# FFN: a third directly computed column pair, Strassen operand combinations built step by step between the direct pairs, and new slots for the scaled inputs and raw weights

A Trainium2 kernel in Tile, reviewed for correctness before it was run.

## The reference

~~~python
import math
import jax, jax.numpy as jnp
from jax import lax
import numpy as np
D_MODEL = 1024
BATCH = 1
SEQ = 512
DEPTH = 2
N_MIXERS = 2
N_CONV = (DEPTH + 1) // 2
N_ATTN = DEPTH // 2
CONV_WIDTH = 31
N_HEADS = 8
HEAD_DIM = D_MODEL // (2 * N_HEADS)
V_DIM = 2 * HEAD_DIM
Q_BLOCK = 128
NUM_BUCKETS = 32
MAX_EXACT = NUM_BUCKETS // 2
MAX_DISTANCE = 128
D_FF = int(math.ceil(8 * D_MODEL / 3 / 256) * 256)
PLE_DIM = 256
EPS = 1e-6
kernel_name = "hybrid_conformer_diffattn_trunk"
def rms_norm(x, g):
    xf = x.astype(jnp.float32)
    y = xf * lax.rsqrt(jnp.mean(xf * xf, axis=-1, keepdims=True) + EPS)
    return (y * g.astype(jnp.float32)).astype(x.dtype)
def layer_norm(x, g, b):
    xf = x.astype(jnp.float32)
    mu = jnp.mean(xf, axis=-1, keepdims=True)
    xc = xf - mu
    var = jnp.mean(xc * xc, axis=-1, keepdims=True)
    y = xc * lax.rsqrt(var + EPS) * g.astype(jnp.float32) + b.astype(jnp.float32)
    return y.astype(x.dtype)
def conformer_conv(x, w_pw1, b_pw1, dw_w, dw_b, ln_g, ln_b, w_pw2, b_pw2):
    a = x @ w_pw1 + b_pw1
    u = a[..., :D_MODEL] * jax.nn.sigmoid(a[..., D_MODEL:])
    u = lax.conv_general_dilated(
        u, dw_w[:, None, :].astype(u.dtype), window_strides=(1,),
        padding=[(CONV_WIDTH - 1, 0)],
        dimension_numbers=("NWC", "WIO", "NWC"),
        feature_group_count=D_MODEL) + dw_b
    u = jax.nn.silu(layer_norm(u, ln_g, ln_b))
    return u @ w_pw2 + b_pw2
def t5_bucket(dist):
    n = jnp.maximum(dist, 0)
    is_small = n < MAX_EXACT
    nf = jnp.maximum(n, 1).astype(jnp.float32)
    large = MAX_EXACT + (jnp.log(nf / MAX_EXACT) / math.log(MAX_DISTANCE / MAX_EXACT)
                         * (NUM_BUCKETS - MAX_EXACT)).astype(jnp.int32)
    large = jnp.minimum(large, NUM_BUCKETS - 1)
    return jnp.where(is_small, n, large)
def diff_attention(x, w_qkv, q_g, k_g, lq1, lk1, lq2, lk2, sub_g, w_o, rel_bias, lambda_init):
    B, S, _ = x.shape
    qkv = x @ w_qkv
    q, k, v = jnp.split(qkv, 3, axis=-1)
    q = rms_norm(q.reshape(B, S, N_HEADS, 2, HEAD_DIM), q_g) * (HEAD_DIM ** -0.5)
    k = rms_norm(k.reshape(B, S, N_HEADS, 2, HEAD_DIM), k_g)
    v = v.reshape(B, S, N_HEADS, V_DIM)
    q = jnp.transpose(q, (0, 2, 3, 1, 4))
    k = jnp.transpose(k, (0, 2, 3, 1, 4))
    v = jnp.transpose(v, (0, 2, 1, 3))
    lam = (jnp.exp(jnp.sum(lq1.astype(jnp.float32) * lk1.astype(jnp.float32)))
           - jnp.exp(jnp.sum(lq2.astype(jnp.float32) * lk2.astype(jnp.float32)))
           + lambda_init)
    n_blk = S // Q_BLOCK
    qb = jnp.moveaxis(q.reshape(B, N_HEADS, 2, n_blk, Q_BLOCK, HEAD_DIM), 3, 0)
    k_pos = jnp.arange(S, dtype=jnp.int32)
    def block(args):
        q_blk, bi = args
        q_pos = bi * Q_BLOCK + jnp.arange(Q_BLOCK, dtype=jnp.int32)
        dist = q_pos[:, None] - k_pos[None, :]
        bias = jnp.transpose(rel_bias[t5_bucket(dist)], (2, 0, 1)).astype(jnp.float32)
        logits = jnp.einsum('bhcqd,bhckd->bhcqk', q_blk, k).astype(jnp.float32)
        logits = logits + bias[None, :, None]
        logits = jnp.where(dist >= 0, logits, -jnp.inf)
        probs = jax.nn.softmax(logits, axis=-1)
        w = probs[:, :, 0] - lam * probs[:, :, 1]
        return jnp.einsum('bhqk,bhkd->bhqd', w.astype(v.dtype), v)
    outs = lax.map(block, (qb, jnp.arange(n_blk, dtype=jnp.int32)))
    o = jnp.transpose(outs, (1, 0, 3, 2, 4)).reshape(B, S, N_HEADS, V_DIM)
    o = rms_norm(o, sub_g) * (1.0 - lambda_init)
    return o.reshape(B, S, N_HEADS * V_DIM) @ w_o
def swiglu(x, w_gate, w_up, w_down):
    return (jax.nn.silu(x @ w_gate) * (x @ w_up)) @ w_down
def setup_inputs(seed: int = 0) -> dict:
    key = jax.random.key(seed)
    ks = iter(jax.random.split(key, 64))
    f32 = jnp.float32
    def nrm(shape, scale):
        return jax.random.normal(next(ks), shape, f32) * scale
    def gain(shape):
        return 1.0 + nrm(shape, 0.05)
    D = D_MODEL
    return {
        "x": nrm((BATCH, SEQ, D), 1.0),
        "p": nrm((DEPTH, BATCH, SEQ, PLE_DIM), 1.0),
        "conv_norm_g": gain((N_CONV, D)),
        "conv_w_pw1": nrm((N_CONV, D, 2 * D), D ** -0.5),
        "conv_b_pw1": nrm((N_CONV, 2 * D), 0.02),
        "conv_dw_w": nrm((N_CONV, CONV_WIDTH, D), CONV_WIDTH ** -0.5),
        "conv_dw_b": nrm((N_CONV, D), 0.02),
        "conv_ln_g": gain((N_CONV, D)),
        "conv_ln_b": nrm((N_CONV, D), 0.02),
        "conv_w_pw2": nrm((N_CONV, D, D), D ** -0.5),
        "conv_b_pw2": nrm((N_CONV, D), 0.02),
        "attn_norm_g": gain((N_ATTN, D)),
        "attn_w_qkv": nrm((N_ATTN, D, 3 * D), D ** -0.5),
        "attn_q_norm_g": gain((N_ATTN, HEAD_DIM)),
        "attn_k_norm_g": gain((N_ATTN, HEAD_DIM)),
        "attn_lambda_q1": nrm((N_ATTN, HEAD_DIM), 0.1),
        "attn_lambda_k1": nrm((N_ATTN, HEAD_DIM), 0.1),
        "attn_lambda_q2": nrm((N_ATTN, HEAD_DIM), 0.1),
        "attn_lambda_k2": nrm((N_ATTN, HEAD_DIM), 0.1),
        "attn_sub_norm_g": gain((N_ATTN, V_DIM)),
        "attn_w_o": nrm((N_ATTN, D, D), D ** -0.5),
        "rel_bias": nrm((NUM_BUCKETS, N_HEADS), 0.5),
        "ffn_norm_g": gain((DEPTH, D)),
        "ffn_w_gate": nrm((DEPTH, D, D_FF), D ** -0.5),
        "ffn_w_up": nrm((DEPTH, D, D_FF), D ** -0.5),
        "ffn_w_down": nrm((DEPTH, D_FF, D), D_FF ** -0.5),
        "ple_norm_g": gain((DEPTH, D)),
        "ple_w_gate": nrm((DEPTH, D, D), D ** -0.5),
        "ple_w_proj": nrm((DEPTH, PLE_DIM, D), PLE_DIM ** -0.5),
    }
def reference(x, p, conv_norm_g, conv_w_pw1, conv_b_pw1, conv_dw_w, conv_dw_b, conv_ln_g,
              conv_ln_b, conv_w_pw2, conv_b_pw2, attn_norm_g, attn_w_qkv, attn_q_norm_g,
              attn_k_norm_g, attn_lambda_q1, attn_lambda_k1, attn_lambda_q2, attn_lambda_k2,
              attn_sub_norm_g, attn_w_o, rel_bias, ffn_norm_g, ffn_w_gate, ffn_w_up, ffn_w_down,
              ple_norm_g, ple_w_gate, ple_w_proj):
    h = x
    for i in range(DEPTH):
        j = i // N_MIXERS
        if i % N_MIXERS == 0:
            u = rms_norm(h, conv_norm_g[j])
            h = h + conformer_conv(u, conv_w_pw1[j], conv_b_pw1[j], conv_dw_w[j], conv_dw_b[j],
                                   conv_ln_g[j], conv_ln_b[j], conv_w_pw2[j], conv_b_pw2[j])
        else:
            lambda_init = 0.8 - 0.6 * math.exp(-0.3 * i)
            u = rms_norm(h, attn_norm_g[j])
            h = h + diff_attention(u, attn_w_qkv[j], attn_q_norm_g[j], attn_k_norm_g[j],
                                   attn_lambda_q1[j], attn_lambda_k1[j], attn_lambda_q2[j],
                                   attn_lambda_k2[j], attn_sub_norm_g[j], attn_w_o[j],
                                   rel_bias, lambda_init)
        u = rms_norm(h, ffn_norm_g[i])
        h = h + swiglu(u, ffn_w_gate[i], ffn_w_up[i], ffn_w_down[i])
        gate = jax.nn.sigmoid(rms_norm(h, ple_norm_g[i]) @ ple_w_gate[i])
        h = h + gate * (p[i] @ ple_w_proj[i])
    return h
_drawn_inputs = setup_inputs
def setup_inputs(seed=0):
    import zlib
    import numpy as np
    out = dict(_drawn_inputs(seed))
    spreads = {}
    factors = {'conv_b_pw1': 3.077,
     'conv_ln_b': 3.371,
     'attn_q_norm_g': 3.123,
     'attn_k_norm_g': 3.233,
     'attn_lambda_k1': 2.939,
     'attn_lambda_k2': 4.573,
     'attn_sub_norm_g': 2.749,
     'ple_norm_g': 5.69}
    for name, (base, spread) in spreads.items():
        noise = np.random.default_rng([zlib.crc32(name.encode()), seed]).standard_normal(out[name].shape)
        drawn = base * np.exp(spread * noise) if base else spread * noise
        out[name] = __import__('jax').numpy.asarray(drawn.astype(out[name].dtype))
    for name, factor in factors.items():
        out[name] = (out[name] * factor).astype(out[name].dtype)
    return out
~~~

## The kernel before

This version passed the check below.

Parts that the change does not touch are left out, as marked.

~~~python
import math
from functools import partial
from contextlib import ExitStack, nullcontext
import numpy as np
import concourse.bass as bass
import concourse.tile as tile
from concourse import mybir
from concourse._compat import with_exitstack
from concourse.masks import make_identity
F32 = mybir.dt.float32
F32R = mybir.dt.float32r
AF = mybir.ActivationFunctionType
ALU = mybir.AluOpType
AX = mybir.AxisListType
PSUM = bass.MemoryType.PSUM
DRAM = bass.MemoryType.DRAM
P = 128
S = 512
D = 1024
NC = D // P
NH = 8
DH = 64
KW = 31
DFF = 2816
FC = DFF // P
PARTS = [(0, 8), (8, 8), (16, 6)]
EPS = 1e-6
LAMBDA_INIT = 0.8 - 0.6 * math.exp(-0.3 * 1)
NEG = -1.0e30
RW = 640
VEC = {}
_at = 0
for _n, _c in (
    ("conv_g", 8), ("b_pw1", 16), ("dw_b", 8), ("ln_g", 8), ("ln_b", 8), ("b_pw2", 8),
    ("attn_g", 8), ("ffn_g0", 8), ("ffn_g1", 8), ("ple_g0", 8), ("ple_g1", 8),
    ("sub_g", 1), ("q_g", 1), ("k_g", 1),
):
    VEC[_n] = (_at, _c)
    _at += _c
NV = _at
SHIFT = 1
WARM = 9
ALONE = (7,)
CUTS = 2
PE_TAPS = (0, 0, 0, 0, 0, 0, 0, 8)
POOL_TAPS = (10, 0, 11, 0, 11, 0, 0, 8)
PHASED = (1, 3, 5, 6)
NPH = 4
FG = P // NPH
LAGS = (KW + NPH - 2) // NPH + 1
LEAD = LAGS - 1
TAPS = []
for _c in range(NC):
    if _c in PHASED:
        TAPS += [(_c, g, m) for g in range(NPH) for m in (0, 4)] + [(_c, None, LAGS - 1)]
    else:
        TAPS += [(_c, j) for j in range(0, PE_TAPS[_c], 4)]
KDUP = "G"
HALVES = slice(0, DH), slice(DH, P)
LT = 2
LA = 3
SQ_ACT = True
PACK = True
E1 = True
GLO = 1
H2 = S // 2
LATE = {1: [(f"A{i}", 1, 2) for i in (0, 1, 2, 3)], 6: [(f"A{i}", 1, 2) for i in (4, 5, 6, 7)], 7: [(f"A{i}", 1, 2) for i in (8, 9, 10, 11)]}
WT = [("wth", 2, 2), ("wth", 2, 2), ("wtl", 2, 2), ("wtl", 2, 2)]
SPACE = (
    ({3: [("C0", 2, 4)] * 2, 4: [("C1", 2, 4)] * 2, 2: [("C2", 2, 4)] * 2, 5: WT, **LATE}, "C5", ("C3", "C3")),
    ({3: [("C0", 2, 4)] * 2, 4: [("C1", 2, 4)] * 2, 2: [(f"D{i}", 1, 2) for i in (0, 1, 4, 5)], 5: WT, **LATE}, "C5", ("C2", "C3")),
)
PLAIN = ((0, 0), (0, 1))
QKV = (("q", 0, (0, 0, 0, 0)), ("v", 0, (0, 1, 1, 0)), ("q", 1, (1, 1, 2, 2)), ("q", 2, (0, 1, 2, 0)), ("v", 1, (1, 2, 2, 2)), ("q", 3, (0, 2, 0, 1)))
@with_exitstack
def trunk(ctx, tc, xT, pT, wts, diag, dww, vec, rel, onehot, lamv, out):
    nc = tc.nc
    V, A, G, T = nc.vector, nc.scalar, nc.gpsimd, nc.tensor
    pool = ctx.enter_context(tc.tile_pool(name="sb", bufs=1))
    psum = ctx.enter_context(tc.tile_pool(name="ps", bufs=1, space=PSUM))
    dram = ctx.enter_context(tc.tile_pool(name="dr", bufs=1, space=DRAM))
    uid = [0]
    def sb(shape, tag, bufs, dt=F32):
        uid[0] += 1
        return pool.tile(shape, dt, tag=tag, name=f"{tag}_{uid[0]}", bufs=bufs)
    def ps(tag, bufs, shape=(P, S)):
        uid[0] += 1
        return psum.tile(list(shape), F32, tag=tag, name=f"{tag}_{uid[0]}", bufs=bufs)
    mm = lambda: ps("mm", 4)
    sc = lambda: ps("sc", 2)
    tp = lambda: ps("tp", 2)
    wk = lambda dt=F32, shape=(P, S): sb(list(shape), "wk", 4, dt)
    big = lambda dt=F32, shape=(P, S): sb(list(shape), "big", 5, dt)
    f = lambda ap: ap.bitcast(F32)
    vt = sb([P, 480], "vec", 1)[:, :NV]
    nc.scalar.dma_start(vt, vec)
    def col(name, i=0):
        a, _ = VEC[name]
        return vt[:, a + i : a + i + 1]
    ident = sb([P, P], "ident", 1)
    make_identity(nc, ident)
    ones_r = sb([P, P], "ones", 1, F32R)
    ones = f(ones_r)
    mhalf = sb([P, 2 * P], "mhalf", 1)[:, :8]
    V.memset(mhalf, -0.5)
    t = wk()[:, 0:P]
    V.memset(t, 1.0)
    V.tensor_copy(ones_r, t)
    t = tp()
    for k in range(WARM):
        T.matmul(t[:, 0:P], ident, ones, start=True, stop=True)
    wnext = [0]
    loaded = [None]
    def weight(n=1024, pieces=1, between=(), eng=V, after=None):
        i = wnext[0]
        wnext[0] += 1
        raw = sb([P, 1024], "wraw", 2)
        hi = sb([P, 1024], "whi", 4, F32R)
        lo = sb([P, 1024], "wlo", 4, F32R)
        for k in range(pieces):
            cut = slice(k * n // pieces, (k + 1) * n // pieces)
            loaded[0] = nc.sync.dma_start(raw[:, cut], wts[i, :, cut])
            if k < len(between):
                between[k]()
            A.copy(hi[:, cut], raw[:, cut])
            with tc.issue_after(after.ins) if after else nullcontext():
                eng.tensor_tensor(lo[:, cut], raw[:, cut], f(hi[:, cut]), ALU.subtract)
        return hi, lo
    def mm3(acc, a, b, first, last):
        (ah, al), (bh, bl) = a, b
        T.matmul(acc, al, bh, start=first, stop=False)
        T.matmul(acc, ah, bl, start=False, stop=False)
        return T.matmul(acc, ah, bh, start=False, stop=last)
    def wpart(w, k):
        return tuple(t[:, k * P : (k + 1) * P] for t in w)
    def both(t):
        return t[:, 0], t[:, 1]
    h = [sb([P, S], f"h{c}", 1) for c in range(NC)]
    def split_scaled(src, scale, hi, lo):
        A.activation(hi, src, AF.Copy, scale=scale)
        V.scalar_tensor_tensor(lo, src, scale, f(hi), ALU.mult, ALU.subtract)
    class Norm:
        def __init__(self, g, acc_engine=None):
            self.g, self.u, self.acc = g, [], sb([P, S], "acc", 1)
            self.eng = acc_engine or G
        def chunk(self, c):
            hi = sb([P, S], f"A{2 * c}", 1, F32R)
            lo = sb([P, S], f"A{2 * c + 1}", 1, F32R)
            split_scaled(h[c], col(self.g, c), hi, lo)
            self.u.append((hi, lo))
            if c == 0:
                A.activation(self.acc, h[c], AF.Square)
            else:
                sq = wk()
                self.square = A.activation(sq, h[c], AF.Square)
                self.last = self.eng.tensor_tensor(self.acc, self.acc, sq, ALU.add)
        def columns(self):
            t = tp()
            for b in range(4):
                T.matmul(t[:, b : b + 1], self.acc[:, b * P : (b + 1) * P], ones[:, 0:1], start=True, stop=True)
            return rsqrt_cols(t[:, 0:4], 4, 1.0 / D)
        def diagonal(self):
            self.dg = diagonal(self.columns())
        def rows(self):
            r = sb([P, S], "rb", 1)
            A.copy(r, spread(self.dg))
            return r
    last_v = [None]
    last_pow = [None]
    def rsqrt_cols(src, n, inv):
        v = sb([P, P // 2], "v8", 2)[:, :8]
        last_v[0] = V.tensor_scalar(v[:, :n], src, inv, EPS, ALU.mult, ALU.add)
        r = sb([P, P // 2], "r8", 2)[:, :8]
        last_pow[0] = G.tensor_tensor(r[:, :n], v[:, :n], mhalf[:, :n], ALU.pow)
        return r[:, :n]
    def diagonal(r):
        dg = wk()
        V.tensor_tensor(
            dg.rearrange("p (b t) -> p b t", b=4),
            ident.unsqueeze(1).to_broadcast([P, 4, P]),
            r.unsqueeze(2).to_broadcast([P, 4, P]),
            ALU.mult,
        )
        return dg
    def spread(dg):
        t = tp()
        T.matmul(t, ones, dg, start=True, stop=True)
        return t
    norm = Norm("conv_g")
    def load(c):
        return lambda: nc.sync.dma_start(h[c], xT[c])
    w0 = weight(pieces=2, between=(load(0),))
    norm.chunk(0)
    w1 = weight(pieces=2, between=(load(1), load(2)))
    pair_loads = [loaded[0]]
    pairs = [(w1, w0)]
    for c in range(3, NC):
        load(c)()
    dwt = sb([P, NC * KW], "C4", 2)
    nc.sync.dma_start(dwt, dww)
    for c in range(1, NC):
        norm.chunk(c)
    def pfeatures(layer, parts):
        for k, (hi, lo) in enumerate(parts):
            raw = sb([P, 1024], "wraw", 2)[:, :S]
            nc.sync.dma_start(raw, pT[layer, :, k * S : (k + 1) * S])
            A.copy(hi, raw)
            (G if layer == 0 else V).tensor_tensor(lo, raw, f(hi), ALU.subtract)
# ... lines 209 to 219 left out
    PAD = KW - 1
# ... lines 221 to 246 left out
    def phased_in(c, src):
        d = dram.tile([P, S], F32, tag=f"pi{c}", name=f"pi{c}")
        nc.sync.dma_start(d, src)
        xs = ups[c] = sb([P, NPH, LEAD + P], "C1", 2)
        G.memset(xs[:, :, :LEAD], 0.0)
        for i in range(NPH):
# ... lines 253 to 256 left out
    def phased_mats(c):
        i = TAPS.index((c, 0, 0))
        mats, k = [], 0
        for g in range(NPH):
            if g < 2:
                two = []
                for m in range(2):
                    two.append(sb([P, 4, P], f"D{(i + k) % 6}", 1))
                    nc.sync.dma_start(two[m], diag[i + 2 * g + m])
                    k += 1
            else:
                both_ = sb([P, 2, 4, P], "C5", 2)
                two = both_[:, 0], both_[:, 1]
                for m in range(2):
                    nc.sync.dma_start(two[m], diag[i + 2 * g + m])
            mats.append(two)
            if g == 0:
                last = sb([P, 4, P], f"D{(i + k) % 6}", 1)
# ... lines 275 to 287 left out
    def phased_out(c):
        o = big()
        A.copy(o, accs[c])
        d = dram.tile([P, S], F32, tag=f"po{c}", name=f"po{c}")
# ... lines 292 to 302 left out
        )
        y.append(both_[:, 0])
    def other_taps(c):
        if c in PHASED:
# ... lines 307 to 331 left out
        if alone:
            last_add[0] = V.tensor_tensor(yc, acc, yc, ALU.add)
        y.append(yc)
    shrow = sb([P, S], "shrow", 1)
    sums = {}
# ... lines 337 to 346 left out
            return
        sq = sums["sq"] = wk()
        A.activation(sq, y[c], AF.Square)
        if c == NC - 1:
            return
        eng = G if c < NC - 2 else V
        eng.tensor_tensor(sums["acc"], sums["acc"], sq, ALU.add)
        if c > 1:
            eng.tensor_tensor(macc, y[1] if c == 2 else macc, y[c], ALU.add)
    def add_moments(a, b, first, last):
        for k in range(8):
            src = (b if k < 4 else a)[:, k % 4 * P : (k % 4 + 1) * P]
            last_moment[0] = T.matmul(sums["cols"][:, k : k + 1], src, ones[:, 0:1], start=first and k == 0, stop=last and k == 7)
        T.matmul(sums["mean"], ones, a, start=first, stop=last)
    for c in range(NC):
        wa, wg = pairs[c]
        if c == 0:
            pg = half(wg)
            norm.diagonal()
            pa = half(wa)
            rb = norm.rows()
        if c + 1 < NC:
            pairs.append((weight(), weight())[::-1])
            pair_loads.append(loaded[0])
        if c > 0:
            pg = half(wg)
            if c - 1 not in PHASED:
                pe_taps(c - 1)
            pa = half(wa)
            if c - 1 in PHASED:
                pe_taps(c - 1)
        tg, ta = big(), big()
        V.tensor_tensor(tg, pg, rb, ALU.mult)
        gated = A.activation(tg, tg, AF.Sigmoid, bias=col("b_pw1", 8 + c))
        if c == NC - 1:
            with tc.issue_after(gated.ins):
                A.activation(sb([P, 8], "lam", 1), vt[:, :8], AF.Silu)
        V.tensor_tensor(ta, pa, rb, ALU.mult)
        if c in PHASED:
            up = big()
            phases, tok = "p (r n) -> p n r", "p (n r) -> p n r"
            V.scalar_tensor_tensor(
                up.rearrange(phases, r=NPH), ta.rearrange(tok, r=NPH), col("b_pw1", c),
                tg.rearrange(tok, r=NPH), ALU.add, ALU.mult,
            )
            phased_in(c, up)
        else:
            up = ups[c] = sb([P, S + PAD], "C0", 2)
            G.memset(up[:, :PAD], 0.0)
            V.scalar_tensor_tensor(up[:, PAD:], ta, col("b_pw1", c), tg, ALU.add, ALU.mult)
        if c > 0:
            other_taps(c - 1)
        if c == 1:
            moments(0)
        elif c > 3:
            moments(c - 3)
    pe_taps(NC - 1)
    other_taps(NC - 1)
    for c in range(NC - 3, NC):
        moments(c)
    pp = []
    def factor(after):
        m = len(pp)
        if m < 6:
            o = sb([P, S], f"D{m}", 1)
        elif m == 6:
            pw.append(sb([P, 2, S], "C4", 2))
            o = pw[2][:, 0]
        else:
            o = pw[2][:, 1]
        with tc.issue_after(after[0].ins):
            pp.append(project(ph, m, pw[m // 4], o))
    pw = [weight(), weight()]
    sums["mean"], sums["cols"] = tp(), tp()[:, 0:8]
    for _ in range(4):
        factor(last_tap)
    with tc.issue_after(last_product[0].ins):
        add_moments(y[NC - 1], sums["sq"], True, False)
        add_moments(macc, sums["acc"], False, True)
    for _ in range(2):
        factor(last_moment)
    vs = sb([P, P // 2], "v8", 2)[:, :8]
    V.tensor_scalar(vs, sums["cols"], 1.0 / D, None, ALU.mult)
    V.tensor_tensor(vs[:, 4:8], vs[:, 4:8], vs[:, 4:8], ALU.mult)
    V.tensor_tensor(vs[:, 0:4], vs[:, 0:4], vs[:, 4:8], ALU.subtract)
    r = rsqrt_cols(vs[:, 0:4], 4, 1.0)
    dg = wk()
    for b in range(4):
        A.activation(dg[:, b * P : (b + 1) * P], ident, AF.Copy, scale=r[:, b : b + 1])
    lrow = tp()
    with tc.issue_after(last_product[0].ins):
        last_product[0] = T.matmul(lrow, ones, dg, start=True, stop=True)
    for _ in range(2):
        factor(last_product)
    with tc.issue_after(last_pow[0].ins):
        drow = wk()
        A.mul(drow, sums["mean"], -1.0 / D)
        for c in range(NC):
            if c < 3:
                V.scalar_tensor_tensor(y[c], sums["mean"], -1.0 / D, y[c], ALU.mult, ALU.add)
            else:
                G.tensor_tensor(y[c], y[c], drow, ALU.add)
    z = []
    scaled = []
    with tc.manual_schedule(engines={V.engine, A.engine}):
        for c in range(NC + 2):
            if c < NC:
                scaled.append(V.tensor_tensor(y[c], y[c], lrow, ALU.mult))
                A.activation(y[c], y[c], AF.Silu, scale=col("ln_g", c), bias=col("ln_b", c))
                z.append((sb([P, S], f"A{2 * c}", 1, F32R), sb([P, S], f"A{2 * c + 1}", 1, F32R)))
                A.copy(z[c][0], y[c])
            if c >= 2:
                V.tensor_tensor(z[c - 2][1], y[c - 2], f(z[c - 2][0]), ALU.subtract)
    def linear(n_in, src, consume, group0=1, before=None, after=None, first=(None,) * 3):
        m = 0
        while m < NC:
            g = group0 if m == 0 else 1
            ws = [weight(n_in * P, after=first[i] if m == 0 else None) for i in range(g)]
            accs = [mm() for _ in range(g)]
            for k in range(n_in):
                if before:
                    before(k)
                for w_, a_ in zip(ws, accs):
                    mm3(a_, wpart(w_, k), src[k], k == 0, k == n_in - 1)
                    if after:
                        after()
            for i in range(g):
                consume(m + i, accs[i])
            m += g
    norm = Norm("ffn_g0")
    def add_conv(m, acc):
        V.scalar_tensor_tensor(h[m], acc, col("b_pw2", m), h[m], ALU.add, ALU.add)
        norm.chunk(m)
    linear(NC, z, add_conv, 3, first=(None, last_add[0], scaled[1]))
    def ffn(norm, after, space):
        homes, rtags, dtags = space
        rb = None
        def home(t, n, size):
            if size == 4:
                w = sb([P, 4, H2], t, n, F32R)
                return [w[:, 0:2], w[:, 2:4]]
            return [sb([P, 2, H2], t, n, F32R)]
        def combinations():
            us = []
            for c in range(NC):
                if c % 2 == 0:
                    us.append(sb([P, 2, S], f"B{4 + c // 2}", 1))
                V.scalar_tensor_tensor(us[c // 2][:, c % 2], h[c], col(norm.g, c), rb, ALU.mult, ALU.mult)
            part = lambda k, t: [us[2 * k + j][:, :, t * H2 : (t + 1) * H2] for j in range(2)]
            b11, b12, b21, b22 = part(0, 0), part(0, 1), part(1, 0), part(1, 1)
            made = {}
            for name, x, y, op in (
                (3, b22, b12, ALU.subtract), (4, b11, b21, ALU.subtract), (2, b11, None, None), (5, b22, None, None),
                (1, b11, b22, ALU.add), (6, b11, b12, ALU.add), (7, b21, b22, ALU.add),
            ):
                places = [home(*t) for t in homes[name]]
                his, los = places[: len(places) // 2], places[len(places) // 2 :]
                his, los = [t for p in his for t in p], [t for p in los for t in p]
                for j in range(2):
                    t = x[j]
                    if y:
                        t = wk(F32, (P, 2, H2))
                        G.tensor_tensor(t, x[j], y[j], op)
                    A.copy(his[j], t)
                    V.tensor_tensor(los[j], t, f(his[j]), ALU.subtract)
                made[name] = [(his[k // 2][:, k % 2], los[k // 2][:, k % 2]) for k in range(4)]
            return made
        turn = [0]
        def two_parts(raw):
            n = raw.shape[-1]
            hi = sb([P, 1024], "whi", 4, F32R)[:, :n]
            lo = sb([P, 1024], "wlo", 4, F32R)[:, :n]
            A.copy(hi, raw)
            V.tensor_tensor(lo, raw, f(hi), ALU.subtract)
            return [tuple(t[:, j : j + S] for t in (hi, lo)) for j in range(0, n, S)]
        def operands(i):
            turn[0] += 1
            r1 = sb([P, 1024], "wraw", 2)
            nc.sync.dma_start(r1, wts[i])
            r2 = sb([P, 1024], rtags, 2)
            nc.sync.dma_start(r2, wts[i + 2])
            nc.gpsimd.dma_start(r2[:, :S], wts[i + 2, :, S:], accum_op=ALU.add)
            d = sb([P, 1024], dtags[turn[0] % 2], 2)
            G.tensor_tensor(d[:, :S], r1[:, :S], r2[:, S:], ALU.subtract)
            G.tensor_tensor(d[:, S:], r1[:, :S], r1[:, S:], ALU.add)
            w = {}
            (w[3],) = two_parts(r1[:, :S])
            nc.gpsimd.dma_start(r1, wts[i + 2], accum_op=ALU.add)
            w[2], w[4] = two_parts(r2)
            w[1], w[5] = two_parts(d)
            w[6], w[7] = two_parts(r1)
            return w
        def swapped(t):
            return bass.AP(t.tensor, t.offset + H2, [list(t.ap[0]), [-H2, 2], [1, H2]])
        def halves(t):
            return t.rearrange("p (a s) -> p a s", a=2)
        def strassen(i, b):
            w = operands(i)
            def product(acc, name):
                for k in range(4):
                    mm3(acc, wpart(w[name], k), b[name][k], k == 0, k == 3)
            vp, qp, mp, xp = mm(), mm(), tp(), sc()
            product(vp[:, H2:], 3)
            product(vp[:, :H2], 4)
            o1, o2 = big(), wk()
            A.copy(o2, vp)
            product(qp[:, H2:], 2)
            product(qp[:, :H2], 5)
            V.tensor_tensor(halves(o2), swapped(qp), halves(o2), ALU.subtract)
            product(mp[:, :H2], 1)
            A.copy(o1[:, :H2], mp[:, :H2])
            A.mul(o1[:, H2:], mp[:, :H2], -1.0)
            V.tensor_tensor(o1, vp, o1, ALU.add)
            V.tensor_tensor(o1, o1, qp, ALU.subtract)
            product(xp[:, H2:], 6)
            product(xp[:, :H2], 7)
            V.tensor_tensor(o1, xp, o1, ALU.add)
            return o1, o2
        comb = None
        for at, (f0, n) in enumerate(PARTS):
            hid = []
            for pair in range(n // 2):
                hi, lo = (sb([P, 2, S], f"B{2 * pair + k}", 1, F32R) for k in range(2))
                for k in range(2):
                    hid.append((hi[:, k], lo[:, k]))
                if (at, pair) in PLAIN:
                    for i in range(2):
                        wg, wu = weight(), weight()
                        pg, pu = mm(), mm()
                        for k in range(NC):
                            mm3(pg, wpart(wg, k), norm.u[k], k == 0, k == NC - 1)
                        if rb is None:
                            norm.diagonal()
                        for k in range(NC):
                            mm3(pu, wpart(wu, k), norm.u[k], k == 0, k == NC - 1)
                        if rb is None:
                            rb = norm.rows()
                        tg, tu = big(), big()
                        V.tensor_tensor(tg, pg, rb, ALU.mult)
                        A.activation(tg, tg, AF.Silu)
                        V.tensor_tensor(tu, pu, rb, ALU.mult)
                        V.tensor_tensor(tu, tu, tg, ALU.mult)
                        A.copy(hi[:, i], tu)
                        V.tensor_tensor(lo[:, i], tu, f(hi[:, i]), ALU.subtract)
                    continue
                if comb is None:
                    comb = combinations()
                i = wnext[0]
                wnext[0] += 4
                gs = strassen(i, comb)
                for t in gs:
                    A.activation(t, t, AF.Silu)
                us = strassen(i + 1, comb)
                for o, (t, g) in enumerate(zip(us, gs)):
                    V.tensor_tensor(t, t, g, ALU.mult)
                    step = H2 - S if o else H2 + S
                    hs, ls = (bass.AP(x.tensor, x.offset + (S if o else 0), [list(x.ap[0]), [step, 2], [1, H2]]) for x in (hi, lo))
                    A.copy(hs, halves(t))
                    V.tensor_tensor(ls, halves(t), f(hs), ALU.subtract)
            def add(m, acc):
                V.tensor_tensor(h[m], acc, h[m], ALU.add)
                if at == len(PARTS) - 1:
                    after.chunk(m)
            linear(n, hid, add, 2)
    def ple(norm, pp, after, last_cuts=1):
        def sums(m, cuts=1):
            w = weight()
            for i in range(cuts):
                cut = slice(i * S // cuts, (i + 1) * S // cuts)
                acc = mm()[:, cut]
                for k in range(NC):
                    mm3(acc, wpart(w, k), tuple(t[:, cut] for t in norm.u[k]), k == 0, k == NC - 1)
                yield m, acc, cut
        def gate(m, acc, cut):
            t = big()[:, cut]
            V.tensor_tensor(t, acc, rb[:, cut], ALU.mult)
            A.activation(t, t, AF.Sigmoid)
            V.tensor_tensor(t, t, pp[m][:, cut], ALU.mult)
            V.tensor_tensor(h[m][:, cut], h[m][:, cut], t, ALU.add)
            after(m, cut)
        first = list(sums(0))
        norm.diagonal()
        second = list(sums(1))
        rb = norm.rows()
        for part in first + second:
            gate(*part)
        for m in range(2, NC):
            for part in sums(m, last_cuts if m == NC - 1 else 1):
                gate(*part)
    n2 = Norm("ple_g0")
    ffn(norm, n2, SPACE[0])
    norm = Norm("attn_g")
    ple(n2, pp, lambda m, cut: norm.chunk(m))
    rl = sb([33, NH], "big", 5)
    V.memset(rl, 1.0)
    oh = sb([33, RW], "C0", 2)
    with tc.issue_after(n2.square.ins):
        nc.scalar.dma_start(rl[0:32, :], rel)
        nc.scalar.dma_start(oh, onehot)
    brow = sb([NH, RW], "C1", 2)
    for k in range(2):
        t = tp()
        T.matmul(t[0:NH, 0 : RW // 2], rl, oh[:, k * (RW // 2) : (k + 1) * (RW // 2)], start=True, stop=True)
        V.tensor_copy(brow[:, k * (RW // 2) : (k + 1) * (RW // 2)], t[0:NH, 0 : RW // 2])
    scr = dram.tile([NH, RW], F32, tag="scr", name="scr")
    nc.scalar.dma_start(scr, brow)
    def bias(hd):
        b = sb([P, S], "bias", 2)
        nc.scalar.dma_start(b, bass.AP(scr.tensor, scr.offset + hd * RW, [[1, P], [1, S]]))
        return b
    lv = wk(F32, (P, 4, DH))
    nc.scalar.dma_start(lv, bass.AP(lamv.tensor, lamv.offset, [[0, P], [DH, 4], [1, DH]]))
    V.tensor_tensor(lv[:, 0:2], lv[:, 0:2], lv[:, 2:4], ALU.mult)
    lam = sb([P, 8], "lam", 1)
    V.tensor_reduce(out=lam[:, 0:2], in_=lv[:, 0:2], op=ALU.add, axis=AX.X)
    A.activation(lam[:, 0:2], lam[:, 0:2], AF.Exp)
    V.tensor_tensor(lam[:, 2:3], lam[:, 1:2], lam[:, 0:1], ALU.subtract)
    V.tensor_scalar(lam[:, 3:4], lam[:, 2:3], -LAMBDA_INIT, None, ALU.add)
    mlam = lam[:, 3:4]
    gains = lam[:, 4:6]
    V.tensor_scalar(gains[:, 0:1], col("q_g"), float(DH) ** -0.5, None, ALU.mult)
    V.tensor_scalar(gains[:, 1:2], col("sub_g"), 1.0 - LAMBDA_INIT, None, ALU.mult)
    u = norm.u
    rcol = [None]
    def slab(n=0):
        ws = [weight(eng=G if i < n else V) for i in range(4)]
        return [
            tuple(t[:, j * S : (j + 1) * S] for t in ws[k])
            for k in range(4)
            for j in range(2)
        ]
    def tokens(ws, tb, between=()):
        acc = mm()
        for k in range(NC):
            a = tuple(t[:, tb * P : (tb + 1) * P] for t in u[k])
            mm3(acc, a, ws[k], k == 0, k == NC - 1)
            if k < len(between) and between[k]:
                between[k]()
        if rcol[0] is None:
            r = sb([P, 4], "rcol", 1)
            V.tensor_copy(r, norm.columns())
            rcol[0] = r
        return acc, rcol[0][:, tb : tb + 1]
    val = {}
    def values(s, ws, tb, between):
        acc, r = tokens(ws, tb, between)
        vt_ = sb([P, 4, 2, P], f"B{4 * s + tb}", 1, F32R)
        a3 = acc.rearrange("p (h d) -> p h d", h=4)
        A.activation(vt_[:, :, 0, :], a3, AF.Copy, scale=r)
        V.scalar_tensor_tensor(vt_[:, :, 1, :], a3, r, f(vt_[:, :, 0, :]), ALU.mult, ALU.subtract)
        for i in range(4):
            val[4 * s + i, tb] = vt_[:, i].rearrange("p a d -> p (a d)")
    qk = {}
    def unit(pair, ws, tb, between):
        if tb == 0:
            qk[pair] = [sb([P, 2, S], f"C{i}", 2, F32R) for i in range(6)]
            for c in range(2):
                with tc.issue_after(n2.last.ins):
                    G.memset(f(qk[pair][4 + c][HALVES[1 - c]]), 0.0)
        acc, r = tokens(ws, tb, between)
        q = big()
        A.activation(q, acc, AF.Copy, scale=r)
        sq = wk()
        if SQ_ACT:
            A.activation(sq, acc, AF.Square, scale=r)
        else:
            G.tensor_tensor(sq, q, q, ALU.mult)
        ss = sb([P, P // 2], "v8", 2)[:, :8]
        V.tensor_reduce(out=ss, in_=sq.rearrange("p (g d) -> p g d", g=8), op=ALU.add, axis=AX.X)
        rs = rsqrt_cols(ss, 8, 1.0 / DH)
        q3 = q.rearrange("p (g d) -> p g d", g=8)
        G.tensor_tensor(q3, q3, rs.unsqueeze(2).to_broadcast([P, 8, DH]), ALU.mult)
        return pair, tb, q
    def unit_end(pair, tb, q):
        t = tp()
        for i in range(4):
            T.transpose(t[:, i * P : (i + 1) * P], q[:, i * P : (i + 1) * P], ident)
        t4 = t.rearrange("p (h c t) -> p h c t", h=2, c=2)
        cut = slice(tb * P, (tb + 1) * P)
        qs, ks, kl = qk[pair][0:2], qk[pair][2:4], qk[pair][4:6]
        qg, kg = gains[:, 0:1], col("k_g")
        for c in range(2):
            own, other = HALVES[c], HALVES[1 - c]
            A.activation(qs[c][own, :, cut], t4[own, :, 0], AF.Copy, scale=qg[own])
            A.activation(ks[c][own, :, cut], t4[own, :, 1], AF.Copy, scale=kg[own])
            if KDUP == "A":
                A.activation(ks[c][other, :, cut], t4[own, :, 1], AF.Copy, scale=kg[own])
            else:
                G.tensor_copy(ks[c][other, :, cut], f(ks[c][own, :, cut]))
        for c in range(2):
            own, other = HALVES[c], HALVES[1 - c]
            V.scalar_tensor_tensor(
                qs[c][other, :, cut], t4[own, :, 0], qg[own], f(qs[c][own, :, cut]), ALU.mult, ALU.subtract)
            V.scalar_tensor_tensor(
                kl[c][own, :, cut], t4[own, :, 1], kg[own], f(ks[c][own, :, cut]), ALU.mult, ALU.subtract)
    biases = {}
    stats = {}
    state = {}
    def stage_s(hd, qb):
# ... lines 746 to 755 left out
        for c in range(2):
            cut = slice(qb * P, (qb + 1) * P)
            if not PACK or n > S // 2:
                acc = sc()
            elif c == 0:
# ... lines 761 to 765 left out
            T.matmul(acc[:, :n], qs[c][:, i, cut], kl[c][:, i, 0:n], start=False, stop=True)
            e = sb([P, S], ("acc", "rb")[qb % 2], 1) if c and E1 else big()
            V.tensor_tensor_reduce(
                out=e[:, :n], in0=acc[:, :n], in1=brev, scale=-1.0, scalar=3.0e38,
                op0=ALU.add, op1=ALU.min, accum_out=st[:, c : c + 1],
            )
            A.activation(e[:, :n], e[:, :n], AF.Exp, scale=-1.0, bias=st[:, c : c + 1], accum_out=st[:, 2 + c : 3 + c])
            es.append(e)
        V.reciprocal(st[:, 4:5], st[:, 3:4])
        V.scalar_tensor_tensor(st[:, 5:6], st[:, 4:5], mlam, st[:, 2:3], ALU.mult, ALU.mult)
# ... lines 776 to 829 left out
    stages = []
    for n in range(len(todo) + LA):
        for stage, at in ((stage_s, n), (stage_t, n - LT), (stage_a, n - LA)):
            if 0 <= at < len(todo):
                stages.append((n, partial(stage, *todo[at])))
    def take(n):
        got, stages[:n] = [s for _, s in stages[:n]], []
        return got
    waiting = None
    for what, at, pace in QKV:
        ws = slab(GLO if at > 0 else 0)
        for tb in range(4):
            between = take(3 * pace[tb])
            between += [None] * (6 - len(between))
            if waiting:
                between.append(partial(unit_end, *waiting))
                waiting = None
            if what == "v":
                values(at, ws, tb, between)
            else:
                waiting = unit(at, ws, tb, between)
    unit_end(*waiting)
    done = [0]
    def step():
# ... lines 854 to 856 left out
        else:
            n = 99
        while done[0] < NH and (n - LA - 3) // 4 > done[0]:
            stage_o(done[0])
            done[0] += 1
    ph = pfeatures(1, [both(sb([P, 2, S], t, 2, F32R)) for t in ("C0", "C1")])
    pp = []
    for m in range(NC):
# ... lines 865 to 872 left out
        else:
            o = o2[:, 1]
        pp.append(project(ph, m, w, o, step))
    def heads_until(k):
        while done[0] <= k:
            step()
    norm = Norm("ffn_g1")
# ... lines 880 to 904 left out
def _layout(a):
# ... lines 906 to 926 left out
    qkv = a["attn_w_qkv"][0]
    for what, at, _ in QKV:
        if what == "v":
            slab = qkv[:, 2 * D + at * S : 2 * D + (at + 1) * S]
        else:
            cols = []
            for hd in (2 * at, 2 * at + 1):
                cols += [qkv[:, hd * P : (hd + 1) * P], qkv[:, D + hd * P : D + (hd + 1) * P]]
            slab = np.concatenate(cols, 1)
# ... lines 936 to 940 left out
    dw = a["conv_dw_w"][0].reshape(KW, NC, P)
    diag = np.zeros((len(TAPS), P, 4, P), dw.dtype)
    f = np.arange(FG)
    for i, (c, *at) in enumerate(TAPS):
        if c not in PHASED:
            for k in range(min(4, PE_TAPS[c] - at[0])):
                diag[i, np.arange(P), k, np.arange(P)] = dw[at[0] + k, c]
            continue
        g0, m0 = at
        for k in range(4):
            g, m = (k, m0) if g0 is None else (g0, m0 + k)
            for a_ in range(NPH):
                for b_ in range(NPH):
# ... lines 954 to 958 left out
    vecs = {
# ... lines 960 to 963 left out
        "q_g": np.tile(a["attn_q_norm_g"][0], 2), "k_g": np.tile(a["attn_k_norm_g"][0], 2),
# ... lines 965 to 977 left out
def kernel(**inputs):
# ... lines 979 to 982 left out
    ins = {
        k: nc.dram_tensor(f"in_{k}", v.shape, mybir.dt.from_np(v.dtype), kind="ExternalInput").ap()
        for k, v in arrays.items()
    }
    out = nc.dram_tensor("out_t", (NC, P, S), F32, kind="ExternalOutput").ap()
# ... lines 988 to 993 left out
~~~

## The change

The feed-forward block now computes three of its eleven column pairs directly. During those pairs the matrix engine has work while the seven Strassen input combinations are prepared. `combinations()` becomes a generator that `feed(PACE)` advances two steps at a time after the direct pairs, so the split and add work hides under matmuls. The combinations that live in the normalised input's slots wait until the last direct pair. The scaled inputs move out of the `B` tags to the operand tags `C2`, `C3` and `C5`, and every third raw weight goes to `C4` for deeper prefetch.

~~~diff
--- before.py
+++ after.py
@@ -66,12 +66,13 @@
 H2 = S // 2
 LATE = {1: [(f"A{i}", 1, 2) for i in (0, 1, 2, 3)], 6: [(f"A{i}", 1, 2) for i in (4, 5, 6, 7)], 7: [(f"A{i}", 1, 2) for i in (8, 9, 10, 11)]}
 WT = [("wth", 2, 2), ("wth", 2, 2), ("wtl", 2, 2), ("wtl", 2, 2)]
 SPACE = (
-    ({3: [("C0", 2, 4)] * 2, 4: [("C1", 2, 4)] * 2, 2: [("C2", 2, 4)] * 2, 5: WT, **LATE}, "C5", ("C3", "C3")),
-    ({3: [("C0", 2, 4)] * 2, 4: [("C1", 2, 4)] * 2, 2: [(f"D{i}", 1, 2) for i in (0, 1, 4, 5)], 5: WT, **LATE}, "C5", ("C2", "C3")),
+    ({3: [("C0", 2, 4)] * 2, 4: [("C1", 2, 4)] * 2, 2: [("C2", 2, 4)] * 2, 5: WT, **LATE}, "C5", ("C3", "C3"), ("C3", "C3", "C5", "C5")),
+    ({3: [("C0", 2, 4)] * 2, 4: [("C1", 2, 4)] * 2, 2: [(f"D{i}", 1, 2) for i in (0, 1, 4, 5)], 5: WT, **LATE}, "C5", ("C2", "C3"), ("C2", "C3", "C5", "C5")),
 )
-PLAIN = ((0, 0), (0, 1))
+PLAIN = ((0,0),(0,1),(0,2))
+PACE = 2
 QKV = (("q", 0, (0, 0, 0, 0)), ("v", 0, (0, 1, 1, 0)), ("q", 1, (1, 1, 2, 2)), ("q", 2, (0, 1, 2, 0)), ("v", 1, (1, 2, 2, 2)), ("q", 3, (0, 2, 0, 1)))
 @with_exitstack
 def trunk(ctx, tc, xT, pT, wts, diag, dww, vec, rel, onehot, lamv, out):
     nc = tc.nc
@@ -478,28 +479,33 @@
         V.scalar_tensor_tensor(h[m], acc, col("b_pw2", m), h[m], ALU.add, ALU.add)
         norm.chunk(m)
     linear(NC, z, add_conv, 3, first=(None, last_add[0], scaled[1]))
     def ffn(norm, after, space):
-        homes, rtags, dtags = space
+        homes, rtags, dtags, utags = space
         rb = None
         def home(t, n, size):
             if size == 4:
                 w = sb([P, 4, H2], t, n, F32R)
                 return [w[:, 0:2], w[:, 2:4]]
             return [sb([P, 2, H2], t, n, F32R)]
+        comb = {}
         def combinations():
             us = []
             for c in range(NC):
                 if c % 2 == 0:
-                    us.append(sb([P, 2, S], f"B{4 + c // 2}", 1))
+                    us.append(sb([P, 2, S], utags[c // 2], 2))
                 V.scalar_tensor_tensor(us[c // 2][:, c % 2], h[c], col(norm.g, c), rb, ALU.mult, ALU.mult)
+                if c % 4 == 3:
+                    yield
             part = lambda k, t: [us[2 * k + j][:, :, t * H2 : (t + 1) * H2] for j in range(2)]
             b11, b12, b21, b22 = part(0, 0), part(0, 1), part(1, 0), part(1, 1)
-            made = {}
             for name, x, y, op in (
                 (3, b22, b12, ALU.subtract), (4, b11, b21, ALU.subtract), (2, b11, None, None), (5, b22, None, None),
                 (1, b11, b22, ALU.add), (6, b11, b12, ALU.add), (7, b21, b22, ALU.add),
             ):
+                if name in LATE:
+                    while (0, len(done_pairs) - 1) in PLAIN and (0, len(done_pairs)) in PLAIN:
+                        yield
                 places = [home(*t) for t in homes[name]]
                 his, los = places[: len(places) // 2], places[len(places) // 2 :]
                 his, los = [t for p in his for t in p], [t for p in los for t in p]
                 for j in range(2):
@@ -508,10 +514,19 @@
                         t = wk(F32, (P, 2, H2))
                         G.tensor_tensor(t, x[j], y[j], op)
                     A.copy(his[j], t)
                     V.tensor_tensor(los[j], t, f(his[j]), ALU.subtract)
-                made[name] = [(his[k // 2][:, k % 2], los[k // 2][:, k % 2]) for k in range(4)]
-            return made
+                    comb[name] = [(his[k // 2][:, k % 2], los[k // 2][:, k % 2]) for k in range(2 * len(his))]
+                    yield
+        def feed(n=1):
+            for _ in range(n):
+                if making:
+                    try:
+                        next(making[0])
+                    except StopIteration:
+                        making.pop()
+        done_pairs = []
+        making = [combinations()]
         turn = [0]
         def two_parts(raw):
             n = raw.shape[-1]
             hi = sb([P, 1024], "whi", 4, F32R)[:, :n]
@@ -520,9 +535,9 @@
             V.tensor_tensor(lo, raw, f(hi), ALU.subtract)
             return [tuple(t[:, j : j + S] for t in (hi, lo)) for j in range(0, n, S)]
         def operands(i):
             turn[0] += 1
-            r1 = sb([P, 1024], "wraw", 2)
+            r1 = sb([P, 1024], "C4" if turn[0] % 3 == 0 else "wraw", 2)
             nc.sync.dma_start(r1, wts[i])
             r2 = sb([P, 1024], rtags, 2)
             nc.sync.dma_start(r2, wts[i + 2])
             nc.gpsimd.dma_start(r2[:, :S], wts[i + 2, :, S:], accum_op=ALU.add)
@@ -561,9 +576,8 @@
             product(xp[:, H2:], 6)
             product(xp[:, :H2], 7)
             V.tensor_tensor(o1, xp, o1, ALU.add)
             return o1, o2
-        comb = None
         for at, (f0, n) in enumerate(PARTS):
             hid = []
             for pair in range(n // 2):
                 hi, lo = (sb([P, 2, S], f"B{2 * pair + k}", 1, F32R) for k in range(2))
@@ -587,11 +601,15 @@
                         V.tensor_tensor(tu, pu, rb, ALU.mult)
                         V.tensor_tensor(tu, tu, tg, ALU.mult)
                         A.copy(hi[:, i], tu)
                         V.tensor_tensor(lo[:, i], tu, f(hi[:, i]), ALU.subtract)
+                        if i == 1:
+                            done_pairs.append(pair)
+                        if pair > 0 or i == 1:
+                            feed(PACE)
                     continue
-                if comb is None:
-                    comb = combinations()
+                while making and any(at == 0 and (at, p) in PLAIN for p in range(pair)):
+                    feed()
                 i = wnext[0]
                 wnext[0] += 4
                 gs = strassen(i, comb)
                 for t in gs:
@@ -606,8 +624,9 @@
             def add(m, acc):
                 V.tensor_tensor(h[m], acc, h[m], ALU.add)
                 if at == len(PARTS) - 1:
                     after.chunk(m)
+                feed()
             linear(n, hid, add, 2)
     def ple(norm, pp, after, last_cuts=1):
         def sums(m, cuts=1):
             w = weight()
~~~

## The check

The check is the build for the chip, then a run in the instruction-level simulator with its race detector on. The run must end, and the outputs must be finite and agree with the reference within bounds. The ways it can end:

A. it passes
B. a data race: two accesses to the same memory (SBUF, PSUM or DRAM) that nothing orders, a PSUM bank conflict among them
C. a semaphore race: a wait that different increments can meet, or an increment or clear that is not ordered with a wait and can change what the wait sees
D. deadlock or hang: instructions wait on each other for ever, whether the build finds the cycle, the simulator stops, or the run times out
E. NaN or inf turns up in an output or on the way
F. wrong values: finite, but they differ from the reference by more than the check allows
G. a read of memory that was never written or still holds another tile's data, or an access out of bounds
H. the build refuses the kernel: no space, an operand or instruction that the hardware rules do not allow, or a check of the builder such as low-precision accumulation
I. the chip stops the program with an error

## The review, before the run

**Late combinations against `norm.u` (A tags, one slot each).** `LATE` writes A0..A11, which hold `norm.u[0..5]`, and pair 2 still reads those.
- The first feed comes at pair 0, i=1, after `done_pairs.append(pair)`, so the length is never 0 at the guard.
- With lengths 1 and 2 both memberships hold and the generator only yields. With length 3, `(0, 3)` is absent and it proceeds.
- Step count: steps 1 and 2 build the four `us` tiles, then names 3, 4, 2 and 5 take two steps each, ten in all. There are five feeds of two, so step 10 lands exactly at pair 2, i=1.
- Names 1, 6 and 7 are therefore traced in the drain at pair 3, after the last direct matmul. No old A tile is read after its successor.

**Completeness before use.** `while making and any(...)` is true at pair 3 and empties the generator before `strassen(i, comb)`. `comb[name]` is entered after j=0 with four slices, but nothing reads it before j=1 has filled the rest. `feed()` in `add` finds `making` empty.

**Closures.** `rb` is set during pair 0, i=0, before the first feed. `h[c]` changes only in `linear`, after the drain. The generator's `us` is its own local.

**C3 and C5, layer 0.** `us` takes both slots of each. The next tiles of these tags are `d` and `r2`, which wait for names 1, 6 and 7 to read `us`. Those names wait for the A slots, hence for pair 2's matmuls. The matmuls need `whi`, `wlo`, `mm` and `big` tiles that all come earlier in tag order. There is no cycle, only lost prefetch.

**wk (four slots).** The late names can hold all four while waiting for A slots. Pair 2 takes no `wk`, because `norm.diagonal()` runs only when `rb is None`. Safe.

**B tags.** `us` no longer uses B4..B7, so pair 2's `hi` and `lo` in B4 and B5 collide with nothing.

**C4, layer 0.** `dwt` is finished with the convolution. `pw[2]` keeps one slot for `pp[6]` and `pp[7]` until `ple`. `r1` on turns 3, 6, 9, 12 and 15 recycles the other slot. It is fully written by `nc.sync.dma_start(r1, wts[i])`, and the accumulate DMA is an ordinary tracked write.

**Layer 1 slots: the place that deserves the least trust.** The new code needs one free slot in each of C2, C3 and C4, and two in C5, while `pp` is alive. The placement of `pp` is in omitted lines.
- If `pp` held both C4 slots or one C5 slot, `r1` or `us` would wait for `ple`, which waits for the block: a deadlock at build.
- The old space table points elsewhere. Name 2 uses D0, D1, D4 and D5, skipping D2 and D3. `d` alternates C2 and C3, as if each had one free slot. `r2` uses C5.
- `pp` needs 16 KiB per partition. D2, D3 and one slot each of C2, C3 and C4 give 2+2+4+4+4 = 16. This fits the new demands exactly.

**Weight order.** A direct pair and a Strassen pair both consume four entries, so later indices do not move. The content of pair (0,2) need not change form. The packing is also omitted. If it did not match, values would be wrong.

**Space and shapes.** `us` and `r1` are 4 KiB per partition, the existing size of these tags. PSUM tags are untouched at 4+2+2 banks. The size-2 homes are 2 KiB, like the A and D tiles.

**Races and numerics.** All new accesses go through tracked tiles with derived semaphores. One more direct pair does not loosen accuracy, and no new function or division appears.

Chances: A 81%, B 2%, C 1%, D 8%, E 1%, F 4%, G 1%, H 2%, I 0%.

Forecast: A

## The result

The version passed the check. It also gave the right result on a Trainium2 chip.

## An earlier try

An earlier version of this change gave wrong values:

~~~text
output 0 (1, 512, 1024): relative error 5.286e-01 (under 2e-2 is asked for); farthest at (0, 451, 1016): -7.970032215118408 for -0.1857185661792755
~~~

From that version to this one:

~~~diff
--- before.py
+++ after.py
@@ -61,22 +61,23 @@
 LA = 3
 SQ_ACT = True
 PACK = True
 E1 = True
 GLO = 1
 H2 = S // 2
 LATE = {1: [(f"A{i}", 1, 2) for i in (0, 1, 2, 3)], 6: [(f"A{i}", 1, 2) for i in (4, 5, 6, 7)], 7: [(f"A{i}", 1, 2) for i in (8, 9, 10, 11)]}
 WT = [("wth", 2, 2), ("wth", 2, 2), ("wtl", 2, 2), ("wtl", 2, 2)]
 SPACE = (
-    ({3: [("C0", 2, 4)] * 2, 4: [("C1", 2, 4)] * 2, 2: [("C2", 2, 4)] * 2, 5: WT, **LATE}, "C5", ("C3", "C3")),
-    ({3: [("C0", 2, 4)] * 2, 4: [("C1", 2, 4)] * 2, 2: [(f"D{i}", 1, 2) for i in (0, 1, 4, 5)], 5: WT, **LATE}, "C5", ("C2", "C3")),
+    ({3: [("C0", 2, 4)] * 2, 4: [("C1", 2, 4)] * 2, 2: [("C2", 2, 4)] * 2, 5: WT, **LATE}, "C5", ("C3", "C3"), ("C3", "C3", "C5", "C5")),
+    ({3: [("C0", 2, 4)] * 2, 4: [("C1", 2, 4)] * 2, 2: [(f"D{i}", 1, 2) for i in (0, 1, 4, 5)], 5: WT, **LATE}, "C5", ("C2", "C3"), ("C2", "C3", "C5", "C5")),
 )
-PLAIN = ((0, 0), (0, 1), (0, 2), (0, 3))
+PLAIN = ((0,0),(0,1),(0,2))
+PACE = 2
 QKV = (("q", 0, (0, 0, 0, 0)), ("v", 0, (0, 1, 1, 0)), ("q", 1, (1, 1, 2, 2)), ("q", 2, (0, 1, 2, 0)), ("v", 1, (1, 2, 2, 2)), ("q", 3, (0, 2, 0, 1)))
 @with_exitstack
 def trunk(ctx, tc, xT, pT, wts, diag, dww, vec, rel, onehot, lamv, out):
     nc = tc.nc
     V, A, G, T = nc.vector, nc.scalar, nc.gpsimd, nc.tensor
     pool = ctx.enter_context(tc.tile_pool(name="sb", bufs=1))
     psum = ctx.enter_context(tc.tile_pool(name="ps", bufs=1, space=PSUM))
     dram = ctx.enter_context(tc.tile_pool(name="dr", bufs=1, space=DRAM))
     uid = [0]
@@ -473,50 +474,64 @@
             for i in range(g):
                 consume(m + i, accs[i])
             m += g
     norm = Norm("ffn_g0")
     def add_conv(m, acc):
         V.scalar_tensor_tensor(h[m], acc, col("b_pw2", m), h[m], ALU.add, ALU.add)
         norm.chunk(m)
     linear(NC, z, add_conv, 3, first=(None, last_add[0], scaled[1]))
     def ffn(norm, after, space):
-        homes, rtags, dtags = space
+        homes, rtags, dtags, utags = space
         rb = None
         def home(t, n, size):
             if size == 4:
                 w = sb([P, 4, H2], t, n, F32R)
                 return [w[:, 0:2], w[:, 2:4]]
             return [sb([P, 2, H2], t, n, F32R)]
+        comb = {}
         def combinations():
             us = []
             for c in range(NC):
                 if c % 2 == 0:
-                    us.append(sb([P, 2, S], f"B{4 + c // 2}", 1))
+                    us.append(sb([P, 2, S], utags[c // 2], 2))
                 V.scalar_tensor_tensor(us[c // 2][:, c % 2], h[c], col(norm.g, c), rb, ALU.mult, ALU.mult)
+                if c % 4 == 3:
+                    yield
             part = lambda k, t: [us[2 * k + j][:, :, t * H2 : (t + 1) * H2] for j in range(2)]
             b11, b12, b21, b22 = part(0, 0), part(0, 1), part(1, 0), part(1, 1)
-            made = {}
             for name, x, y, op in (
                 (3, b22, b12, ALU.subtract), (4, b11, b21, ALU.subtract), (2, b11, None, None), (5, b22, None, None),
                 (1, b11, b22, ALU.add), (6, b11, b12, ALU.add), (7, b21, b22, ALU.add),
             ):
+                if name in LATE:
+                    while (0, len(done_pairs) - 1) in PLAIN and (0, len(done_pairs)) in PLAIN:
+                        yield
                 places = [home(*t) for t in homes[name]]
                 his, los = places[: len(places) // 2], places[len(places) // 2 :]
                 his, los = [t for p in his for t in p], [t for p in los for t in p]
                 for j in range(2):
                     t = x[j]
                     if y:
                         t = wk(F32, (P, 2, H2))
                         G.tensor_tensor(t, x[j], y[j], op)
                     A.copy(his[j], t)
                     V.tensor_tensor(los[j], t, f(his[j]), ALU.subtract)
-                made[name] = [(his[k // 2][:, k % 2], los[k // 2][:, k % 2]) for k in range(4)]
-            return made
+                    comb[name] = [(his[k // 2][:, k % 2], los[k // 2][:, k % 2]) for k in range(2 * len(his))]
+                    yield
+        def feed(n=1):
+            for _ in range(n):
+                if making:
+                    try:
+                        next(making[0])
+                    except StopIteration:
+                        making.pop()
+        done_pairs = []
+        making = [combinations()]
         turn = [0]
         def two_parts(raw):
             n = raw.shape[-1]
             hi = sb([P, 1024], "whi", 4, F32R)[:, :n]
             lo = sb([P, 1024], "wlo", 4, F32R)[:, :n]
             A.copy(hi, raw)
             V.tensor_tensor(lo, raw, f(hi), ALU.subtract)
             return [tuple(t[:, j : j + S] for t in (hi, lo)) for j in range(0, n, S)]
         def operands(i):
@@ -556,19 +571,18 @@
             product(mp[:, :H2], 1)
             A.copy(o1[:, :H2], mp[:, :H2])
             A.mul(o1[:, H2:], mp[:, :H2], -1.0)
             V.tensor_tensor(o1, vp, o1, ALU.add)
             V.tensor_tensor(o1, o1, qp, ALU.subtract)
             product(xp[:, H2:], 6)
             product(xp[:, :H2], 7)
             V.tensor_tensor(o1, xp, o1, ALU.add)
             return o1, o2
-        comb = None
         for at, (f0, n) in enumerate(PARTS):
             hid = []
             for pair in range(n // 2):
                 hi, lo = (sb([P, 2, S], f"B{2 * pair + k}", 1, F32R) for k in range(2))
                 for k in range(2):
                     hid.append((hi[:, k], lo[:, k]))
                 if (at, pair) in PLAIN:
                     for i in range(2):
                         wg, wu = weight(), weight()
@@ -582,37 +596,42 @@
                         if rb is None:
                             rb = norm.rows()
                         tg, tu = big(), big()
                         V.tensor_tensor(tg, pg, rb, ALU.mult)
                         A.activation(tg, tg, AF.Silu)
                         V.tensor_tensor(tu, pu, rb, ALU.mult)
                         V.tensor_tensor(tu, tu, tg, ALU.mult)
                         A.copy(hi[:, i], tu)
                         V.tensor_tensor(lo[:, i], tu, f(hi[:, i]), ALU.subtract)
+                        if i == 1:
+                            done_pairs.append(pair)
+                        if pair > 0 or i == 1:
+                            feed(PACE)
                     continue
-                if comb is None:
-                    comb = combinations()
+                while making and any(at == 0 and (at, p) in PLAIN for p in range(pair)):
+                    feed()
                 i = wnext[0]
                 wnext[0] += 4
                 gs = strassen(i, comb)
                 for t in gs:
                     A.activation(t, t, AF.Silu)
                 us = strassen(i + 1, comb)
                 for o, (t, g) in enumerate(zip(us, gs)):
                     V.tensor_tensor(t, t, g, ALU.mult)
                     step = H2 - S if o else H2 + S
                     hs, ls = (bass.AP(x.tensor, x.offset + (S if o else 0), [list(x.ap[0]), [step, 2], [1, H2]]) for x in (hi, lo))
                     A.copy(hs, halves(t))
                     V.tensor_tensor(ls, halves(t), f(hs), ALU.subtract)
             def add(m, acc):
                 V.tensor_tensor(h[m], acc, h[m], ALU.add)
                 if at == len(PARTS) - 1:
                     after.chunk(m)
+                feed()
             linear(n, hid, add, 2)
     def ple(norm, pp, after, last_cuts=1):
         def sums(m, cuts=1):
             w = weight()
             for i in range(cuts):
                 cut = slice(i * S // cuts, (i + 1) * S // cuts)
                 acc = mm()[:, cut]
                 for k in range(NC):
                     mm3(acc, wpart(w, k), tuple(t[:, cut] for t in norm.u[k]), k == 0, k == NC - 1)
~~~

## Which parts matter

Each of these was run through the same check:

- the change without its part at lines 493 to 502 (from `us.append(sb([P, 2, S], f"B{4 + c // 2}", 1))`) of the kernel before: passed the check

## Why

**Reading `h` before the residual add.** This is the place that an earlier try decides.
- The scaled inputs come from `V.scalar_tensor_tensor(us[c // 2][:, c % 2], h[c], col(norm.g, c), rb, ALU.mult, ALU.mult)`. They must see `h` as it was when `rb` was computed.
- `add` overwrites it with `V.tensor_tensor(h[m], acc, h[m], ALU.add)`, traced in `linear(n, hid, add, 2)` at the end of each part.
- The earlier try had `PLAIN = ((0, 0), (0, 1), (0, 2), (0, 3))`, the whole first part. Its `if comb is None: comb = combinations()` was first reached at part 1, pair 0, after the first part's `linear` had updated every `h[m]`. The combinations then mixed a new `h` with an old `rb`.
- Tile orders accesses as the code states them, so this gave finite wrong values (relative error 5.286e-01), and the message reports no race.
- In the passing version the first two generator steps read all eight `h[c]` in the first `feed(PACE)`, at pair 0, `i == 1`. Pair 3 of part 0 is a Strassen pair that drains the rest. Both come before the first `add`.

The two versions also differ in tags and in the number of direct pairs, so that run alone does not isolate the cause. The code order by itself is enough to make the values wrong.

**All seven combinations before use.** There are 16 yields: two for `us` and two for each of seven names. Five feeds of two give ten, which end after name 5. `while making and any(...)` runs the rest at pair 3, before `strassen(i, comb)`. If that drain were missing, `comb[1]` would not yet exist at that point (not run).

**Late homes over `norm.u`.** Names 1, 6 and 7 write `A0` to `A11`. By the count above they are traced only in the drain, after the last direct matmul.
- The guard on `LATE` is therefore first evaluated with `done_pairs` at length 3, where it lets the generator through. At `PACE = 2` with three direct pairs it never holds anything back.
- The run without lines 493 to 502 passed. By line count that range takes in the guard, the new `us` tags and the `us` yields.
- Without those yields there are eight steps before name 1, so name 1 falls at pair 2, `i == 1`, still after the last direct matmul. A larger `PACE` without the guard is not run.

**`us` in C2, C3, C5 instead of B4 to B7.** The same run shows that the old tags pass when the guard and the `us` yields are left out with them, so in that form the move is not needed for correctness. With the old tags, pair 2's `hi` and `lo` share B4 and B5 with `us` tiles that names 1 and 6 still read later in the code. The pass fits a release that waits for every accessor of the old tile. What the move gains in time is not shown.

**Slots.** `r1` in `C4` is fully written by `nc.sync.dma_start(r1, wts[i])` before the accumulate DMA. In layer 0 `pw[2]` keeps one of the two `C4` slots and `r1` recycles the other. In layer 1 the placement of `pp` is in omitted lines. The build and run show that the slots suffice, but not with what margin.

**Weights.** Either kind of pair consumes four entries, so later indices do not shift. The packing of pair (0,2) is in omitted lines, and the pass shows that it follows `PLAIN` or otherwise matches.

## On a chip

A simulator pass alone leaves open timing and PSUM state left by earlier kernels; here a Trainium2 run also gave the right result. The PSUM page says that `has_written` bits persist between kernels, and in the feed-forward block each accumulation group begins with `start=True`, because `mm3` gets `k == 0` as `first` (the code). Whether the change is faster is not shown by any run above.

## The review in hindsight

The forecast was right. The step that decided it was: "`h[c]` changes only in `linear`, after the drain." That is the order which the earlier try lacked, although the review gave it half a line and put its least trust in the layer 1 slots. Its step count of ten, ending at pair 2, `i == 1`, was also exact and closed the question of the `A` slots.

One sentence can mislead, though it is not wrong. "With lengths 1 and 2 both memberships hold and the generator only yields" is true of the guard if it is reached at those lengths. By the review's own count the generator does not reach the guard until the drain, so the guard is idle at this `PACE`. The run without lines 493 to 502, which by line count take in the guard, passed.

The slot budget for layer 1 was reasoned from the old `SPACE` table, since the lines that place `pp` are left out. The pass agrees with that estimate but does not prove the layout it guessed.

## What to carry to other kernels

When a change moves where a derived value is computed, find the next in-place update of its source and check on which side of it the computation now falls. Dependency tracking follows the order of the code, so an operand read after its update can give finite wrong values with no race reported, as in the earlier try. When preparation is spread over a generator, count the steps against the feeds and find the drain that stands before the first use. The same count shows whether a guard ever acts; here it did not at the chosen pace.
